# Spreading the expert slot-numbering matmuls and the last expert's selection transposes over the second gate/up chunk, in other PSUM banks

A Trainium2 kernel in raw Bass, reviewed for correctness before it was run.

## The reference

~~~python
import math
import jax, jax.numpy as jnp
from jax import lax
import numpy as np
D_MODEL = 1024
BATCH = 1
SEQ = 128
DEPTH = 1
DEC_BATCH = 1
DEC_SEQ = 256
PAST_LEN = 128
GRID_W = 64
N_HEADS = 8
HEAD_DIM = 64
V_DIM = 2 * HEAD_DIM
AXIS_DIM = HEAD_DIM // 2
ROPE_THETA = 10000.0
N_FOURIER_GROUPS = 4
FOURIER_GROUP = D_MODEL // N_FOURIER_GROUPS
D_FF = 2816
N_EXPERTS = 8
TOP_K = 2
Q_BLOCK = 128
EPS = 1e-6
SUBLN_EPS = 1e-5
N_MOD = 6
LAMBDA_INIT_0 = 0.8 - 0.6 * math.exp(-0.3 * 0)
kernel_name = "hybrid_diffattn_fnet_prefix_diffusion_step"
F32 = jnp.float32
def rmsnorm(x, g, eps=EPS):
    xf = x.astype(F32)
    y = xf * lax.rsqrt(jnp.mean(xf * xf, axis=-1, keepdims=True) + eps)
    return (y * g.astype(F32)).astype(x.dtype)
def adaln(cond, w, b, dtype):
    m = jax.nn.silu(cond.astype(F32)) @ w.astype(F32) + b.astype(F32)
    m = m.reshape(cond.shape[0], 1, N_MOD, D_MODEL).astype(dtype)
    return tuple(m[:, :, i] for i in range(N_MOD))
def modulate(h, shift, scale):
    return h * (1.0 + scale) + shift
def axial_rope_tables(length):
    rows = length // GRID_W
    row = jnp.repeat(jnp.arange(rows), GRID_W).astype(F32)
    col = jnp.tile(jnp.arange(GRID_W), rows).astype(F32)
    inv = 1.0 / (ROPE_THETA ** (jnp.arange(0, AXIS_DIM, 2, dtype=F32) / AXIS_DIM))
    ar = row[:, None] * inv[None, :]
    ac = col[:, None] * inv[None, :]
    ang = jnp.concatenate([ar, ar, ac, ac], axis=-1)
    return jnp.cos(ang), jnp.sin(ang)
def apply_axial_rope(x, cos, sin):
    xf = x.astype(F32)
    hf = AXIS_DIM // 2
    rot = jnp.concatenate([-xf[..., hf:AXIS_DIM], xf[..., :hf],
                           -xf[..., AXIS_DIM + hf:], xf[..., AXIS_DIM:AXIS_DIM + hf]], axis=-1)
    c = cos[:, None, None, :]
    s = sin[:, None, None, :]
    return (xf * c + rot * s).astype(x.dtype)
def diff_lambda(lq1, lk1, lq2, lk2, lambda_init):
    return (jnp.exp(jnp.sum(lq1.astype(F32) * lk1.astype(F32)))
            - jnp.exp(jnp.sum(lq2.astype(F32) * lk2.astype(F32))) + lambda_init)
def diff_project(h, w_qkv):
    b, l, _ = h.shape
    q, k, v = jnp.split(h @ w_qkv, 3, axis=-1)
    return (q.reshape(b, l, N_HEADS, 2, HEAD_DIM),
            k.reshape(b, l, N_HEADS, 2, HEAD_DIM),
            v.reshape(b, l, N_HEADS, V_DIM))
def diff_attend(q, k, v, lam):
    b, lq = q.shape[:2]
    nb = lq // Q_BLOCK
    qb = q.reshape(b, nb, Q_BLOCK, N_HEADS, 2, HEAD_DIM).transpose(1, 0, 2, 3, 4, 5)
    vf = v.astype(F32)
    scale = HEAD_DIM ** -0.5
    def one_block(qblk):
        s = jnp.einsum('bqhmd,bkhmd->bhmqk', qblk, k, preferred_element_type=F32) * scale
        p = jax.nn.softmax(s, axis=-1)
        a = p[:, :, 0] - lam * p[:, :, 1]
        return jnp.einsum('bhqk,bkhe->bqhe', a, vf)
    o = lax.map(one_block, qb)
    return o.transpose(1, 0, 2, 3, 4).reshape(b, lq, N_HEADS, V_DIM).astype(q.dtype)
def diff_out(o, subln_g, w_o, lambda_init):
    b, l = o.shape[:2]
    o = rmsnorm(o, subln_g, SUBLN_EPS) * (1.0 - lambda_init)
    return o.reshape(b, l, N_HEADS * V_DIM) @ w_o
def fourier_mix(h, w_f):
    b, l, d = h.shape
    hg = h.astype(F32).reshape(b, l, N_FOURIER_GROUPS, FOURIER_GROUP)
    f = jnp.fft.fft2(hg, axes=(1, 3), norm='ortho').real
    return f.reshape(b, l, d).astype(h.dtype) @ w_f
def swiglu(h, w_gu, w_down):
    g, u = jnp.split(h @ w_gu, 2, axis=-1)
    return (jax.nn.silu(g) * u) @ w_down
def moe_swiglu(h, w_router, w_gu_e, w_down_e):
    shp = h.shape
    hf = h.reshape(-1, D_MODEL)
    probs = jax.nn.softmax((hf @ w_router).astype(F32), axis=-1)
    topv, topi = lax.top_k(probs, TOP_K)
    topv = topv / jnp.sum(topv, axis=-1, keepdims=True)
    gates = jnp.sum(jax.nn.one_hot(topi, N_EXPERTS, dtype=F32) * topv[..., None], axis=1)
    out = jnp.zeros(hf.shape, F32)
    for e in range(N_EXPERTS):
        out = out + gates[:, e:e + 1] * swiglu(hf, w_gu_e[e], w_down_e[e]).astype(F32)
    return out.reshape(shp).astype(h.dtype)
def setup_inputs(seed: int = 0) -> dict:
    key = jax.random.key(seed)
    ks = iter(jax.random.split(key, 40))
    nrm = lambda shape, s: jax.random.normal(next(ks), shape, F32) * s
    gain = lambda n: 1.0 + 0.02 * jax.random.normal(next(ks), (n,), F32)
    d = D_MODEL
    inv_d = d ** -0.5
    return {
        "x_prompt": nrm((BATCH, SEQ, d), 1.0),
        "x_sample": nrm((DEC_BATCH, DEC_SEQ, d), 1.0),
        "c": nrm((DEC_BATCH, d), 1.0),
        "cache_k_0": nrm((DEC_BATCH, PAST_LEN, N_HEADS, 2 * HEAD_DIM), 1.0),
        "cache_v_0": nrm((DEC_BATCH, PAST_LEN, N_HEADS, V_DIM), 1.0),
        "c_ctx": nrm((d,), 1.0),
        "ada_w_0": nrm((d, N_MOD * d), 0.5 * inv_d),
        "ada_b_0": nrm((N_MOD * d,), 0.02),
        "norm1_g_0": gain(d),
        "norm2_g_0": gain(d),
        "w_qkv_0": nrm((d, 3 * N_HEADS * 2 * HEAD_DIM), inv_d),
        "lambda_q1_0": nrm((HEAD_DIM,), 0.1),
        "lambda_k1_0": nrm((HEAD_DIM,), 0.1),
        "lambda_q2_0": nrm((HEAD_DIM,), 0.1),
        "lambda_k2_0": nrm((HEAD_DIM,), 0.1),
        "subln_g_0": gain(V_DIM),
        "w_o_0": nrm((N_HEADS * V_DIM, d), inv_d),
        "w_gu_0": nrm((d, 2 * D_FF), inv_d),
        "w_down_0": nrm((D_FF, d), D_FF ** -0.5),
        "ada_w_1": nrm((d, N_MOD * d), 0.5 * inv_d),
        "ada_b_1": nrm((N_MOD * d,), 0.02),
        "norm1_g_1": gain(d),
        "norm2_g_1": gain(d),
        "w_fourier_1": nrm((d, d), inv_d),
        "w_router_1": nrm((d, N_EXPERTS), inv_d),
        "w_gu_e_1": nrm((N_EXPERTS, d, 2 * D_FF), inv_d),
        "w_down_e_1": nrm((N_EXPERTS, D_FF, d), D_FF ** -0.5),
        "final_norm_g": gain(d),
    }
def reference(x_prompt, x_sample, c, cache_k_0, cache_v_0, c_ctx,
              ada_w_0, ada_b_0, norm1_g_0, norm2_g_0, w_qkv_0,
              lambda_q1_0, lambda_k1_0, lambda_q2_0, lambda_k2_0, subln_g_0, w_o_0,
              w_gu_0, w_down_0,
              ada_w_1, ada_b_1, norm1_g_1, norm2_g_1, w_fourier_1,
              w_router_1, w_gu_e_1, w_down_e_1,
              final_norm_g):
    lam0 = diff_lambda(lambda_q1_0, lambda_k1_0, lambda_q2_0, lambda_k2_0, LAMBDA_INIT_0)
    x = x_prompt
    bp, lp, _ = x.shape
    s1, sc1, g1, s2, sc2, g2 = adaln(c_ctx[None, :], ada_w_0, ada_b_0, x.dtype)
    h = modulate(rmsnorm(x, norm1_g_0), s1, sc1)
    q, k, v = diff_project(h, w_qkv_0)
    o = diff_attend(q, k, v, lam0)
    x = x + g1 * diff_out(o, subln_g_0, w_o_0, LAMBDA_INIT_0)
    k_ctx_0 = k.reshape(bp, lp, N_HEADS, 2 * HEAD_DIM)
    v_ctx_0 = v
    x = x + g2 * swiglu(modulate(rmsnorm(x, norm2_g_0), s2, sc2), w_gu_0, w_down_0)
    s1, sc1, g1, s2, sc2, g2 = adaln(c_ctx[None, :], ada_w_1, ada_b_1, x.dtype)
    x = x + g1 * fourier_mix(modulate(rmsnorm(x, norm1_g_1), s1, sc1), w_fourier_1)
    x = x + g2 * moe_swiglu(modulate(rmsnorm(x, norm2_g_1), s2, sc2), w_router_1, w_gu_e_1, w_down_e_1)
    y_prompt = rmsnorm(x, final_norm_g)
    x = x_sample
    bs, ls, _ = x.shape
    cos, sin = axial_rope_tables(ls)
    s1, sc1, g1, s2, sc2, g2 = adaln(c, ada_w_0, ada_b_0, x.dtype)
    h = modulate(rmsnorm(x, norm1_g_0), s1, sc1)
    q, k, v = diff_project(h, w_qkv_0)
    q = apply_axial_rope(q, cos, sin)
    k = apply_axial_rope(k, cos, sin)
    pl = cache_k_0.shape[1]
    k_all = jnp.concatenate([k, cache_k_0.reshape(bs, pl, N_HEADS, 2, HEAD_DIM).astype(k.dtype)], axis=1)
    v_all = jnp.concatenate([v, cache_v_0.astype(v.dtype)], axis=1)
    o = diff_attend(q, k_all, v_all, lam0)
    x = x + g1 * diff_out(o, subln_g_0, w_o_0, LAMBDA_INIT_0)
    x = x + g2 * swiglu(modulate(rmsnorm(x, norm2_g_0), s2, sc2), w_gu_0, w_down_0)
    s1, sc1, g1, s2, sc2, g2 = adaln(c, ada_w_1, ada_b_1, x.dtype)
    x = x + g1 * fourier_mix(modulate(rmsnorm(x, norm1_g_1), s1, sc1), w_fourier_1)
    x = x + g2 * moe_swiglu(modulate(rmsnorm(x, norm2_g_1), s2, sc2), w_router_1, w_gu_e_1, w_down_e_1)
    y_sample = rmsnorm(x, final_norm_g)
    return (y_prompt, y_sample, k_ctx_0, v_ctx_0)
_drawn_inputs = setup_inputs
def setup_inputs(seed=0):
    import zlib
    import numpy as np
    out = dict(_drawn_inputs(seed))
    spreads = {}
    factors = {'norm1_g_0': 3.117,
     'norm2_g_0': 5.082,
     'lambda_k1_0': 3.571,
     'lambda_q2_0': 3.299,
     'lambda_k2_0': 4.447,
     'subln_g_0': 8.0,
     'norm1_g_1': 52.994,
     'norm2_g_1': 8.987,
     'final_norm_g': 9.599,
     'cache_k_0': 8.0,
     'cache_v_0': 8.0}
    for name, (base, spread) in spreads.items():
        noise = np.random.default_rng([zlib.crc32(name.encode()), seed]).standard_normal(out[name].shape)
        drawn = base * np.exp(spread * noise) if base else spread * noise
        out[name] = __import__('jax').numpy.asarray(drawn.astype(out[name].dtype))
    for name, factor in factors.items():
        out[name] = (out[name] * factor).astype(out[name].dtype)
    return out
~~~

## The kernel before

This version passed the check below.

Parts that the change does not touch are left out, as marked.

~~~python
from contextlib import ExitStack
import numpy as np
import concourse.bass as bass
from concourse import mybir
F32 = mybir.dt.float32
F32R = mybir.dt.float32r
I32 = mybir.dt.int32
U32 = mybir.dt.uint32
ALU = mybir.AluOpType
ACT = mybir.ActivationFunctionType
AX = mybir.AxisListType
P = 128
D = 1024
KC = D // P
TILES = 3
TOK = TILES * P
COND = (0, 1, 1)
HEADS = 8
HD = 64
D_FF = 2816
N_EXP = 8
FFC = D_FF // 256
EPS = 1e-6
SUBLN_EPS = 1e-5
LAMBDA_INIT = 0.2
SCALE = HD ** -0.5
HALF = 512
UNIT = 2048
RAW = 6
RING = 3
# ... lines 31 to 37 left out
FFN_UNITS = ffn_units()
NU = len(FFN_UNITS)
QKV_UNITS = [("qkv", n, kh) for kh in range(2) for n in range(2)] + [("qkv", n, kh) for n in range(2, 6) for kh in range(2)]
ITEMS = HEADS * TILES
FOLDED = (1, 4)
BY_PE = tuple(g for g in range(1, 6) if g not in FOLDED)
FOLD_QKV = {1: (0,), 2: (1,), 3: (2,), 5: (3,), 7: (4, 5), 9: (6, 7)}
ROPE_AT = {3: 0, 4: 1, 6: 2, 8: 3}
FIRST = 8
SPLIT_WO_AT = (19,)
# ... lines 48 to 75 left out
STREAM = stream_before_experts()
SPLIT_AT = [u for u, it in enumerate(STREAM) if it[0] not in ("ada", "half")]
HALF_AT = [u for u, it in enumerate(STREAM) if it[0] == "half"]
ADA_AT = [u for u, it in enumerate(STREAM) if it[0] == "ada"]
QKV0, WO0 = 0, len(QKV_UNITS)
FFN0 = WO0 + 4
WF0 = FFN0 + NU
MOE0 = WF0 + 4
MOE_U0 = len(STREAM)
EXTRA = (2 * TOK) // (P + 1)
CHUNKS = ((0, 1024), (1024, 1024), (2048, 768))
NC = len(CHUNKS)
RINGM = 4
AHEAD = 3
LAST = N_EXP - 1
TURN_K = 2
TURN_X_K = 5
TURN_LAST_N = 2
LAST_UNITS = 3
def moe_units():
    def gu(e, c):
        return [("gu", e, c, k) for k in range(KC)]
    def down(e, c):
        return [("down", e, c, g) for g in range(CHUNKS[c][1] // 256)]
    out = []
    for e in range(N_EXP):
        out += gu(e, 0)
        if e:
            out += down(e - 1, NC - 1)
        for c in range(1, NC):
            out += gu(e, c) + down(e, c - 1)
    return out + down(LAST, NC - 1)
MU = moe_units()
NM = len(MU)
def last_of(kind, e, c):
    return max(m for m, u in enumerate(MU) if u[:3] == (kind, e, c))
def width(m):
    return 2 * CHUNKS[MU[m][2]][1] if MU[m][0] == "gu" else 2 * D
def build(nc, t):
    with ExitStack() as ctx:
        def sb(name, shape, dt=F32, stack=ctx):
            return stack.enter_context(nc.sbuf_tensor(name, shape, dt))
        def sem(name):
            return ctx.enter_context(nc.semaphore(name))
        ps = ctx.enter_context(nc.psum_tensor("ps", [P, 8, HALF], F32))
# ... lines 121 to 127 left out
        gbc = sb("gbc", [P, 2, D])
        ident = sb("ident", [P, P])
        iota = sb("iota", [P, P])
        tri = sb("tri", [P, P])
# ... lines 132 to 189 left out
        send_f = sb("send_f", [P, N_EXP])
        vals = sb("vals", [P, TILES, N_EXP, 2])
        pick_to = sb("pick_to", [P, N_EXP], I32)
        send_to = sb("send_to", [P, N_EXP], I32)
# ... lines 194 to 265 left out
        def experts(s):
            return (first_or_last(s), rows_or_last(s), sb("et", [P, D], F32, s),
                    sb("ring_hi_more", [P, UNIT], F32R, s), sb("ring_lo_more", [P, UNIT], F32R, s),
                    one_or_other(s),
                    sb("eh", [P, D], F32, s), parts_or_choice(s),
                    sb("sel", [P, 2, TILES, P], F32, s), sb("selx", [P, TILES, P], F32, s),
                    sb("selT", [P, TOK], F32R, s))
        ((rows, acc), (xg, y_rows, y_hi, y_lo, sel_y), et, ring_hi_more, ring_lo_more, (xe, (x_tok, x_hT, x_y)),
         eh, (eh_hi, eh_lo, sel_h), sel, selx, selT) = over(experts)
        last_hi, last_lo = xe[:, (LAST + 1) % 2, 0], xe[:, (LAST + 1) % 2, 1]
        choice = [sel[:, 0], sel[:, 1], sel_y[:, 0], sel_y[:, 1], sel_h[:, 0], sel_h[:, 1], sel_h[:, 2], selx[:]]
        ehi = [ring_hi[:, i, :] for i in range(RING)] + [ring_hi_more[:]]
        elo = [ring_lo[:, i, :] for i in range(RING)] + [ring_lo_more[:]]
        rows_dram = nc.dram_tensor("rows_dram", (TOK, D), F32, kind="Internal").ap()
        gate_dram = nc.dram_tensor("gate_dram", (4, 2, D), F32, kind="Internal").ap()
        acc_dram = nc.dram_tensor("acc_dram", (TOK + P, D), F32, kind="Internal").ap()
# ... lines 282 to 367 left out
        WAVE_BANKS = (4, 2, 0, 4)
        COMB_BANKS = ((6, 7, 0), (1, 2, 3))
        NORMS = ((0, 0, 0, 1, 16), (1, 1, 2, 0, 24), (3, 0, 3, 1, 32), (4, 1, 5, 0, 40))
# ... lines 371 to 473 left out
        def _(pool):
# ... lines 475 to 519 left out
            def further_blocks():
                pool.wait_ge(cnt_ready, 1)
                pool.tensor_scalar(ext[:, 0, :], cnt[:], float(P), None, ALU.is_gt)
                link(pool.tensor_scalar(ext[:, 1, :], cnt[:], float(2 * P), None, ALU.is_gt))
# ... lines 524 to 639 left out
            pool.wait_ge(rows_stored, 16 * TILES)
            pool.wait_ge(idx_ready, 1)
            bring_rows(1)
            further_blocks()
# ... lines 644 to 666 left out
        def _(act):
            act.dma_start(ident[:], t["ident"]).then_inc(ident_loaded, 16)
            row = 0
            for name, n in (("norm1_g_0", 8), ("norm2_g_0", 8), ("norm1_g_1", 8), ("norm2_g_1", 8), ("subln_g_0", 1)):
                act.dma_start(gvecs[row:row + n, :], t[name].rearrange("(k p) -> k p", p=P)).then_inc(gvecs_loaded, 16)
                row += n
            def split_hi(s):
                u = SPLIT_AT[s]
                wait_loaded(act, u)
                if s >= RING:
                    act.wait_ge(unit_used, s - RING + 1)
                act.activation(ring_hi[:, s % RING, :], raw[:, u % RAW, :], ACT.Copy).then_inc(hi_ready, 1)
            def x_ready(n, k):
                if n == 0:
# ... lines 681 to 683 left out
            def norm_rows(n):
# ... lines 685 to 688 left out
                def scaled(k):
                    act.wait_ge(rstd_ready, 3 * n + k + 1)
                    act.activation(xn[:, k, :], x[:, k, :], ACT.Copy, scale=rstd[:, n, k:k + 1]).then_inc(xn_ready, 1)
                square(0)
                square(1)
# ... lines 694 to 711 left out
            def high_part(n, split, k):
                act.wait_ge(h32_ready, 3 * (n + 1) + k + 1)
                act.wait_ge(h32_upper, 3 * (n + 1) + k + 1)
                act.activation(h_hi[:, :, k * P:(k + 1) * P], h32[:, :, k * P:(k + 1) * P],
                               ACT.Copy).then_inc(hhi_ready, 1)
            act.wait_ge(vecsT_sb, 1)
            act.activation(cond_t[:].rearrange("p c k -> p (c k)"), vecsT[:, 0:16], ACT.Tanh,
# ... lines 719 to 722 left out
            for k in range(TILES):
                act.wait_ge(xT_ps, 2 * k + 1)
                act.activation(h32[:, 4:8, k * P:(k + 1) * P], ps[:, k, :].rearrange("p (q n) -> p q n", q=4),
                               ACT.Copy).then_inc(xb_sb, 1)
            split_hi(QKV0)
            def first_high(hf, k):
                act.wait_ge(h32_ready, 3 * hf + k + 1)
                act.wait_ge(h32_upper, 3 * hf + k + 1)
                part = (slice(None), slice(4 * hf, 4 * hf + 4), slice(k * P, (k + 1) * P))
                act.activation(h_hi[part], h32[part], ACT.Copy).then_inc(hhi_ready, 1)
            def first_modulate(hf):
                act.wait_ge(mod_a_ready, hf + 1)
# ... lines 735 to 749 left out
            for s in range(len(QKV_UNITS) + 1):
                if s and s + 2 < len(QKV_UNITS):
                    split_hi(QKV0 + s + 2)
                if s and QKV_UNITS[s - 1][2] == 1:
                    n = QKV_UNITS[s - 1][1]
                    dst = (qbuf, kbuf, v)[n // 2]
                    for k in range(TILES):
# ... lines 757 to 760 left out
                        act.activation(dst[:, k, (n % 2) * HALF:(n % 2 + 1) * HALF],
                                       ps[:, (n % 2) * 3 + k, :], ACT.Copy).then_inc(qkv_sb, 1)
            def exps(i):
                n = P if i % 3 == 0 else TOK
# ... lines 765 to 771 left out
            def map_turned(i):
                n = P if i % 3 == 0 else TOK
                act.wait_ge(aT_ps, i + 1)
                if i >= 2:
                    act.wait_ge(o_ps, i - 1)
                act.activation(aT[:, i % 2, 0:n], ps[:, 4, 0:n], ACT.Copy).then_inc(aT_sb, 1)
            def keys_turned(h):
                act.wait_ge(qkT_ps, h + 1)
                if h >= 2:
                    act.wait_ge(score_ps, 3 * (h - 1))
                act.activation(kT[:, h % 2, :], ps[:, 6, :], ACT.Copy).then_inc(kT_sb, 1)
            keys_turned(0)
            exps(0)
# ... lines 785 to 800 left out
            for k in range(TILES):
                act.wait_ge(xT_ps, 6 + k + 1)
                for q in range(2):
                    ins = act.activation(h_hi[:, 4 * q:4 * q + 4, k * P:(k + 1) * P],
                                         ps[:, 2 * k + q, :].rearrange("p (q n) -> p q n", q=4), ACT.Copy,
                                         scale=sub_g[:, 0:1])
                ins.then_inc(hhi_ready, 1)
# ... lines 808 to 813 left out
            for s in range(NU + 1):
                if s and FFN_UNITS[s - 1][0] == "gu" and FFN_UNITS[s - 1][2] == 1:
# ... lines 816 to 823 left out
                    for j in range(2):
                        act.wait_ge(ffh_ready, 2 * c + j + 1)
                        act.activation(ff_hi[:, c % 2, j, :], hb[:, j, :], ACT.Copy).then_inc(ffhi_ready, 1)
                if s + 2 < NU:
                    split_hi(FFN0 + s + 2)
            norm_rows(2)
            modulate(2, 3, None)
            for k in range(TILES):
                act.wait_ge(dft1_ps, 2 * k + 1)
                act.wait_ge(xT_ps, 3 * 4 + 3)
                for g in range(2):
                    src = ps[:, 2 * k, g * 256:(g + 1) * 256].rearrange("p (u n) -> p u n", u=2)
                    for to, part in turned(src, g):
                        ins = act.activation(waves[:, :, k, g, to], part, ACT.Copy)
                ins.then_inc(dft1_act, 1)
            split_hi(WF0)
            for g in range(5):
                if g < 4:
                    act.wait_ge(dft2_ps, g + 1)
                    if g >= 2:
                        act.wait_ge(ft_sum, g - 1)
                    act.activation(tnh[:, g % 2, :], ps[:, WAVE_BANKS[g], 0:TOK], ACT.Copy).then_inc(ft_even, 1)
                if g:
                    act.wait_ge(ft_sum, g)
                    act.activation(h_hi[:, 2 * g - 2:2 * g, :], h32[:, 2 * g - 2:2 * g, :], ACT.Copy).then_inc(ft_hi, 1)
            split_hi(WF0 + 1)
            split_hi(WF0 + 2)
            split_hi(WF0 + 3)
            def hi(m):
                wait_moe_loaded(act, m)
                w = width(m)
                act.wait_ge(unit_used, MOE0 + max(0, m - RINGM + 1))
                act.activation(ehi[m % RINGM][:, 0:w], raw[:, (MOE_U0 + m) % RAW, 0:w], ACT.Copy).then_inc(hi_ready, 1)
            norm_rows(3)
            modulate(3, 4, None)
# ... lines 859 to 864 left out
            for k in range(TILES):
                act.wait_ge(tokT_ps, 2 * k + 2)
                act.activation(rows[:, k, :].rearrange("p (a n) -> p a n", a=2), ps[:, 2 * k:2 * k + 2, :],
                               ACT.Copy).then_inc(rows_ready, 1)
                act.wait_ge(rows_ready, k + 1)
                act.dma_start(rows_dram[k * P:(k + 1) * P, :], rows[:, k, :]).then_inc(rows_stored, 16)
            def high_xe(e, half, bank):
                act.wait_ge(xe_ps, 2 * e + half + 1)
                act.activation(xe[:, e % 2, 0, 4 * half:4 * half + 4, :],
                               ps[:, bank, :].rearrange("p (k n) -> p k n", k=4), ACT.Copy).then_inc(xe_hi_ready, 1)
            def high_eh(e, c):
                last = (e, c) == (LAST, NC - 1)
                if NC * e + c and not last:
                    act.wait_ge(unit_used, used_by("down", *((e, c - 1) if c else (e - 1, NC - 1))))
                for half in range(2):
                    n = min(4, CHUNKS[c][1] // P - 4 * half)
                    act.wait_ge(ehT_ps, 2 * (NC * e + c) + half + 1)
                    act.activation((last_hi if last else eh_hi)[:, 4 * half:4 * half + n, :],
                                   ps[:, 6 + half, 0:n * P].rearrange("p (s n) -> p s n", s=n),
                                   ACT.Copy).then_inc(eh_hi_ready, 1)
            def tanh_gate(e, c):
                w = CHUNKS[c][1]
# ... lines 887 to 892 left out
            def keep_y(e):
                if e < LAST:
                    act.wait_ge(unit_used, used_by("down", e, NC - 1))
                    if e:
                        act.wait_ge(y_sent, 16 * e)
                    else:
                        act.wait_ge(idx_ready, 1)
                    act.activation(y_rows[:].rearrange("p (a n) -> p a n", a=2), ps[:, 4:6, :], ACT.Copy,
                                   scale=slot_gate[:, e:e + 1]).then_inc(y_sb, 1)
                else:
                    for half in range(2):
                        act.wait_ge(y_half, half + 1)
                        act.activation(y_hi[:, half * HALF:(half + 1) * HALF], ps[:, 4 + half, :], ACT.Copy,
                                       scale=slot_gate[:, e:e + 1]).then_inc(ey_hi_ready, 1)
            for half in range(2):
                high_xe(0, half, half)
            hi(RING - 1)
            for m in range(NM + 1):
                if m:
                    kind, e, c, n = MU[m - 1]
                    if kind == "gu" and n == KC - 1:
                        tanh_gate(e, c)
                        if (e, c) == (0, 0):
                            act.wait_ge(selT_ps, 1)
                            act.activation(selT[:], ps[:, 7, 0:TOK], ACT.Copy).then_inc(selT_sb, 1)
                    if kind == "down" and m == last_of("down", e, c) + 1 and c == NC - 1:
                        keep_y(e)
                if m + AHEAD < NM:
                    if m:
                        hi(m + AHEAD)
                    else:
                        for a in range(RING, AHEAD + 1):
                            hi(a)
                if m == NM:
                    break
                kind, e, c, n = MU[m]
                if kind == "gu" and n == TURN_K and NC * e + c:
                    high_eh(*((e, c - 1) if c else (e - 1, NC - 1)))
                if kind == "gu" and n == TURN_X_K and c == NC - 1 and e < LAST:
                    for half in range(2):
                        high_xe(e + 1, half, 6 + half)
                if kind == "down" and n == TURN_LAST_N and (e, c) == (LAST, NC - 2):
                    high_eh(e, NC - 1)
            act.wait_ge(meta_ready, 1)
            blocks = act.value_load(meta[0:1, EXTRA:EXTRA + 1], min_val=0, max_val=EXTRA)
            with act.If(blocks > 0):
                with act.Fori(0, EXTRA) as b:
                    act.wait_ge(x_selT_ps, b + 1)
                    act.activation(selT[:], ps[:, 2, 0:TOK], ACT.Copy).then_inc(x_selT_sb, 1)
                    act.wait_ge(x_tok_ps, b + 1)
                    act.activation(x_tok[:].rearrange("p (a k) n -> p a (k n)", a=2), ps[:, 0:2, :],
                                   ACT.Copy).then_inc(x_tok_sb, 1)
                    for m, (kind, c, kh) in enumerate(FFN_UNITS):
                        if (kind == "gu" and kh == 1 and c) or (kind == "down" and c == FFC - 1):
                            cc = c - 1 if kind == "gu" else c
                            act.wait_ge(x_hT_ps, FFC * b + cc + 1)
                            act.activation(x_hT[:], ps[:, 0, 0:256].rearrange("p (s n) -> p s n", s=2),
                                           ACT.Copy).then_inc(x_hT_sb, 1)
                        if kind == "gu" and kh == 1:
                            act.wait_ge(x_used, NU * b + m + 1)
                            act.activation(et[:, 0:256], ps[:, 3, 0:256], ACT.Tanh, scale=0.5).then_inc(x_tanh, 1)
                    act.wait_ge(x_used, NU * b + NU)
                    act.activation(x_y[:].rearrange("p (a n) -> p a n", a=2), ps[:, 4:6, :],
                                   ACT.Copy).then_inc(x_y_sb, 1)
                act.wait_ge(x_comb_sb, 6 * EXTRA)
            act.end_ifs()
# ... lines 959 to 970 left out
        def _(dve):
# ... lines 972 to 1322 left out
            dve.wait_ge(ident_loaded, 16)
            link(dve.tensor_tensor_reduce(o_junk[:], ident[:], iota[:], 1.0, 0.0, ALU.mult, ALU.add, pidx[:]))
            for k in range(TILES):
                dve.tensor_scalar(vals[:, k, :, 0], pidx[:].to_broadcast([P, N_EXP]), float(P * k + 1), None, ALU.add)
            dve.tensor_scalar(empty_to[:], pidx[:].to_broadcast([P, N_EXP]), float(TOK + 1), None, ALU.add)
            lo(0)
# ... lines 1329 to 1350 left out
            link(dve.tensor_tensor(gate[:], oh1[:], oh2[:], ALU.add))
            dve.tensor_copy(vals[:, :, :, 1], gate[:])
            dve.tensor_copy(gate_col[:], gate[:, :, LAST])
            link(dve.memset(posm[:, :, N_EXP:], -1.0))
# ... lines 1355 to 1359 left out
            def select(e):
                dve.tensor_tensor(choice[e], iota[:].unsqueeze(1).to_broadcast([P, TILES, P]),
                                  posm[:, :, e:e + 1].to_broadcast([P, TILES, P]), ALU.is_equal).then_inc(sel_ready, 1)
            def low_xe(e, half, bank):
# ... lines 1364 to 1371 left out
                    blocks = slice(4 * half, 4 * half + n)
                    to, high = (last_lo, last_hi) if (e, c) == (LAST, NC - 1) else (eh_lo, eh_hi)
                    dve.tensor_tensor(to[:, blocks, :], ps[:, 6 + half, 0:n * P].rearrange("p (s n) -> p s n", s=n),
                                      high[:, blocks, :].bitcast(F32), ALU.subtract).then_inc(eh_lo_ready, 1)
            def hidden(e, c):
                n, w = NC * e + c, CHUNKS[c][1]
                pair = lambda a: a[:, 0:w].rearrange("p (a n) -> p a n", a=2)
                dve.wait_ge(et_ready, n + 1)
                if n:
                    dve.wait_ge(ehT_ps, 2 * n)
                gate_of, up_of = gate_and_up(c)
                dve.scalar_tensor_tensor(pair(eh), pair(et), 1.0, gate_of,
                                         ALU.add, ALU.mult).then_inc(ea_ready, 1)
                dve.wait_ge(ea_ready, n + 1)
                dve.scalar_tensor_tensor(pair(eh), pair(eh), 0.5, up_of,
                                         ALU.mult, ALU.mult).then_inc(eh_ready, 1)
            dve.wait_ge(acc_zeroed, 64)
            select(0)
            numbers_of = ps[:, 6, 64:80].rearrange("p (e c) -> p e c", c=2)
            lo(1)
            for half in range(2):
                low_xe(0, half, half)
            dve.wait_ge(cnt_ps, 1)
            dve.tensor_copy(cnt[:], ps[:, 6, 96:96 + N_EXP]).then_inc(cnt_ready, 1)
            lo(2)
            def numbers_out():
                dve.wait_ge(idx_ps, N_EXP)
                dve.tensor_scalar(pick_to[:, 1:N_EXP], numbers_of[:, 1:N_EXP, 0], -1.0, 0.0, ALU.add, ALU.max)
                link(dve.scalar_tensor_tensor(send_f[:], numbers_of[:, :, 0], 0.0, empty_to[:], ALU.is_equal, ALU.mult))
                dve.tensor_copy(slot_gate[:], numbers_of[:, :, 1])
                dve.scalar_tensor_tensor(send_to[:], numbers_of[:, :, 0], -1.0, send_f[:], ALU.add, ALU.add).then_inc(idx_ready, 1)
            for m in range(NM + 1):
                if m:
                    kind, e, c, n = MU[m - 1]
                    if kind == "gu" and n == KC - 1:
                        hidden(e, c)
                        if (e, c) == (0, 0):
                            numbers_out()
                    if m == NM:
                        break
                if RING <= m + AHEAD < NM:
                    lo(m + AHEAD)
                if m + 1 < N_EXP:
                    select(m + 1)
                kind, e, c, n = MU[m]
                if kind == "gu" and n == TURN_K and NC * e + c:
                    low_eh(*((e, c - 1) if c else (e - 1, NC - 1)))
                if kind == "gu" and n == TURN_X_K and c == NC - 1 and e < LAST:
                    for half in range(2):
                        low_xe(e + 1, half, 6 + half)
                if kind == "down" and n == TURN_LAST_N and (e, c) == (LAST, NC - 2):
                    low_eh(e, NC - 1)
            def add_to_x(n, count, added):
                k, half = n // 2, n % 2
                cols = slice(half * HALF, (half + 1) * HALF)
                dve.scalar_tensor_tensor(acc[:, k, cols], ps[:, 6 + half, :], gate_col[:, k:k + 1],
                                         gbc[:, COND[k], cols], ALU.mult, ALU.mult).then_inc(x_scaled, 1)
                dve.wait_ge(x_scaled, count)
                dve.tensor_tensor(x[:, k, cols], x[:, k, cols], acc[:, k, cols], ALU.add).then_inc(added, 1)
            def low_y(half):
                cols = slice(half * HALF, (half + 1) * HALF)
                dve.wait_ge(ey_hi_ready, half + 1)
                dve.scalar_tensor_tensor(y_lo[:, cols], ps[:, 4 + half, :], slot_gate[:, LAST:LAST + 1],
                                         y_hi[:, cols].bitcast(F32), ALU.mult, ALU.subtract).then_inc(ey_lo_ready, 1)
# ... lines 1436 to 1494 left out
        def _(pe):
# ... lines 1496 to 1517 left out
            def ada_turn(g):
                pe.wait_ge(mrow_ready, g + 2)
                for q in range(4):
                    ins = pe.transpose(ps[:, 7, q * P:(q + 1) * P], mrow[:, g % 2, q * P:(q + 1) * P], ident[:])
                ins.then_inc(modT_ps, 1)
            pe.wait_ge(ident_loaded, 16)
            pe.wait_ge(cvecs_loaded, 2 * 16)
            pe.transpose(ps[:, 6, 0:16], cvecs[:], ident[0:16, 0:16]).then_inc(vecsT_ps, 1)
            pe.wait_ge(cond_ready, 1)
            def first_unit(hf, n):
# ... lines 1528 to 1537 left out
            def first_turn(hf):
                pe.wait_ge(mrow_ready, hf + 1)
                for q in range(2):
                    at = 256 * hf + q * P
                    ins = pe.transpose(ps[:, 7, q * P:(q + 1) * P], mrow[:, 0, at:at + P], ident[:])
                ins.then_inc(modT_ps, 1)
            first_unit(0, 0)
            pe.wait_ge(gvecs_loaded, 5 * 16)
            pe.transpose(ps[:, 6, 16:49], gvecs[:], ident[0:33, 0:33]).then_inc(vecsT_ps, 1)
            first_unit(0, 1)
            def turn_rows(wait, between=None):
                for k in range(TILES):
# ... lines 1550 to 1552 left out
                    for q in range(KC):
                        ins = pe.transpose(ps[:, 2 * k + q // 4, (q % 4) * P:(q % 4 + 1) * P],
                                           xn[:, k, q * P:(q + 1) * P], ident[:])
                    ins.then_inc(xT_ps, 1)
            def turn_normed(n, between=None):
                turn_rows(lambda k: pe.wait_ge(xn_ready, 2 * n + k + 1) if k < 2 else pe.wait_ge(xn_last, n + 1),
                          between)
            for k in range(TILES):
# ... lines 1561 to 1564 left out
                for q in (4, 5, 6, 7, 0, 1, 2, 3):
                    out = ps[:, k, (q - 4) * P:(q - 3) * P] if q > 3 else ps[:, 3 + q, k * P:(k + 1) * P]
                    ins = pe.transpose(out, xn[:, k, q * P:(q + 1) * P], ident[:])
                    if q in (3, 7):
                        ins.then_inc(xT_ps, 1)
# ... lines 1570 to 1605 left out
            def turn_heads(h):
# ... lines 1607 to 1616 left out
                for k in range(TILES):
                    pe.transpose(ps[:, 5, k * P:(k + 1) * P], qbuf[:, k, cols], ident[:])
                    pe.transpose(ps[:, 6, k * P:(k + 1) * P], kbuf[:, k, cols], ident[:])
                pe.transpose(ps[:, 6, TOK:HALF], gbc[:, 0, cols], ident[:]).then_inc(qkT_ps, 1)
            def scores(i):
                h, k = i // 3, i % 3
# ... lines 1623 to 1632 left out
            def turn_map(i):
# ... lines 1634 to 1636 left out
                for b in range(1 if i % 3 == 0 else 3):
                    ins = pe.transpose(ps[:, 4, b * P:(b + 1) * P], amap[:, i % 2, b * P:(b + 1) * P], ident[:])
                ins.then_inc(aT_ps, 1)
            def values(i):
# ... lines 1641 to 1781 left out
            def turn_back(n):
                for q in range(4):
                    ins = pe.transpose(ps[:, n, q * P:(q + 1) * P],
                                       h32[:, 4 * (n % 2) + q, (n // 2) * P:(n // 2 + 1) * P], ident[:])
                ins.then_inc(tokT_ps, 1)
            for n in range(2 * TILES):
# ... lines 1788 to 1791 left out
                out = ps[:, 6, k * N_EXP:(k + 1) * N_EXP]
                for b in range(k):
                    pe.matmul(out, ones[:].to_broadcast([P, P]), mask[:, b, :], start=(b == 0), stop=False)
                ins = pe.matmul(out, tri[:], mask[:, k, :], start=(k == 0), stop=True)
            ins.then_inc(pos_ps, 1)
            def select_rows():
                pe.wait_ge(rows_ready, TILES)
                pe.wait_ge(sel_ready, 1)
                for half in range(2):
                    for q in range(4):
                        kc = 4 * half + q
                        for k in range(TILES):
                            ins = pe.matmul(ps[:, half, q * P:(q + 1) * P], rows[:, k, kc * P:(kc + 1) * P], choice[0][:, k, :],
                                            start=(k == 0), stop=(k == TILES - 1))
                    ins.then_inc(xe_ps, 1)
            def number_slots(e):
                pe.wait_ge(sel_ready, e + 1)
                for k in range(TILES):
                    ins = pe.matmul(ps[:, 6, 64 + 2 * e:66 + 2 * e], choice[e][:, k, :], vals[:, k, e, :],
                                    start=(k == 0), stop=(k == TILES - 1))
                ins.then_inc(idx_ps, 1)
            def turn_gathered(e, banks):
                pe.wait_ge(xg_loaded, 16 * e)
                for half in range(2):
                    for q in range(4):
                        kc = 4 * half + q
                        ins = pe.transpose(ps[:, banks + half, q * P:(q + 1) * P], xg[:, kc * P:(kc + 1) * P], ident[:])
                    ins.then_inc(xe_ps, 1)
            def turn_hidden(e, c):
                for half in range(2):
                    n = min(4, CHUNKS[c][1] // P - 4 * half)
                    for q in range(n):
                        g, r = (4 * half + q) // 2, q % 2
                        rows_of = eh[:, 256 * g:256 * g + 256].rearrange("p (i s) -> p s i", s=2)[:, r, :]
                        ins = pe.transpose(ps[:, 6 + half, q * P:(q + 1) * P], rows_of, ident[:])
                    ins.then_inc(ehT_ps, 1)
            def bring_back(half):
                if half:
                    pe.wait_ge(acc_loaded, 16)
                    for k in range(TILES):
                        pe.matmul(ps[:, COMB_BANKS[half][k], :], ident[:], acc[:, k, HALF:], start=True, stop=False)
                pe.wait_ge(ey_lo_ready, half + 1)
                for k in range(TILES):
                    for r, part in enumerate((y_hi, y_lo)):
                        ins = pe.matmul(ps[:, COMB_BANKS[half][k], :], selT[:, k * P:(k + 1) * P],
                                        part[:, half * HALF:(half + 1) * HALF], start=(r == 0 and half == 0), stop=(r == 1))
                    ins.then_inc(comb_ps, 1)
            select_rows()
            for k in range(TILES):
                ins = pe.matmul(ps[:, 6, 96:96 + N_EXP], ones[:].to_broadcast([P, P]), mask[:, k, :],
                                start=(k == 0), stop=(k == TILES - 1))
            ins.then_inc(cnt_ps, 1)
            def number_others():
                pe.wait_ge(cnt_ready, 1)
                for e in range(N_EXP):
                    number_slots(e)
                for k in range(TILES):
                    ins = pe.transpose(ps[:, 7, k * P:(k + 1) * P], selx[:, k, :], ident[:])
                ins.then_inc(selT_ps, 1)
            for m in range(NM - LAST_UNITS):
                kind, e, c, n = MU[m]
                before = (e, c - 1) if c else (e - 1, NC - 1)
                if kind == "gu":
                    if n == 0 and c == 0:
                        pe.wait_ge(xe_lo_ready, 2 * e + 2)
                    if n == 0 and (e, c) == (0, 1):
                        number_others()
                    if n == 0 and NC * e + c:
                        pe.wait_ge(eh_ready, NC * e + c)
                    if n == TURN_K and (e, c) == (0, 1):
                        pe.wait_ge(selT_sb, 1)
                        pe.wait_ge(idx_ready, 1)
                    if n == TURN_K and NC * e + c:
                        if c == 2 or (c == 1 and e):
                            pe.wait_ge(eh_lo_ready, 2 * (NC * e + c - 1))
                        elif c == 0:
                            pe.wait_ge(xe_lo_ready, 2 * e + 2)
                        turn_hidden(*before)
                    if n == TURN_X_K and c == NC - 1 and e < LAST:
                        pe.wait_ge(eh_lo_ready, 2 * (NC * e + c))
                        turn_gathered(e + 1, 6)
                    pe.wait_ge(lo_ready, MOE0 + m + 1)
                    for b in range(2 * CHUNKS[c][1] // HALF):
                        w = slice(b * HALF, (b + 1) * HALF)
                        ins = mm3(ps[:, b, :], xe[:, e % 2, 0, n, :], xe[:, e % 2, 1, n, :],
                                  ehi[m % RINGM][:, w], elo[m % RINGM][:, w], n == 0, n == KC - 1)
                else:
                    if n == TURN_LAST_N and (e, c) == (LAST, NC - 2):
                        pe.wait_ge(eh_ready, NC * e + c + 2)
                        turn_hidden(e, c + 1)
                    if n == 0:
                        if c == 0 and e:
                            pe.wait_ge(y_sb, e)
                        pe.wait_ge(eh_lo_ready, 2 * (NC * e + c + 1))
                    pe.wait_ge(lo_ready, MOE0 + m + 1)
                    final = m == last_of("down", e, NC - 1)
                    for r in range(2):
                        for half in range(2):
                            w = slice(r * D + half * HALF, r * D + (half + 1) * HALF)
                            ins = mm3(ps[:, 4 + half, :], eh_hi[:, 2 * n + r, :], eh_lo[:, 2 * n + r, :],
                                      ehi[m % RINGM][:, w], elo[m % RINGM][:, w],
                                      c == 0 and n == 0 and r == 0, final and r == 1)
                ins.then_inc(unit_used, 1)
            pe.wait_ge(eh_lo_ready, 2 * NC * N_EXP)
            for half in range(2):
                for n in range(LAST_UNITS):
                    m = NM - LAST_UNITS + n
                    pe.wait_ge(lo_ready, MOE0 + m + 1)
                    for r in range(2):
                        w = slice(r * D + half * HALF, r * D + (half + 1) * HALF)
                        ins = mm3(ps[:, 4 + half, :], last_hi[:, 2 * n + r, :], last_lo[:, 2 * n + r, :],
                                  ehi[m % RINGM][:, w], elo[m % RINGM][:, w], False, n == LAST_UNITS - 1 and r == 1)
# ... lines 1904 to 1910 left out
            with pe.If(blocks > 0):
                with pe.Fori(0, EXTRA) as b:
                    pe.wait_ge(x_sel, b + 1)
                    for k in range(TILES):
                        ins = pe.transpose(ps[:, 2, k * P:(k + 1) * P], sel[:, 0, k, :], ident[:])
                    ins.then_inc(x_selT_ps, 1)
                    for k in range(TILES):
                        ins = pe.matmul(ps[:, 6, 0:2], sel[:, 0, k, :], vals[:, k, 0, :],
                                        start=(k == 0), stop=(k == TILES - 1))
                    ins.then_inc(x_idx_ps, 1)
                    pe.wait_ge(x_rows_loaded, 16 * b + 16)
                    for q in range(KC):
                        ins = pe.transpose(ps[:, q // 4, (q % 4) * P:(q % 4 + 1) * P], xg[:, q * P:(q + 1) * P], ident[:])
                    ins.then_inc(x_tok_ps, 1)
                    pe.wait_ge(x_tok_sb, b + 1)
                    pe.wait_ge(x_selT_sb, b + 1)
                    def turn_extra(c):
                        pe.wait_ge(x_h, FFC * b + c + 1)
                        for s in range(2):
                            ins = pe.transpose(ps[:, 0, s * P:(s + 1) * P], eh[:, s * P:(s + 1) * P], ident[:])
                        ins.then_inc(x_hT_ps, 1)
                    for m, (kind, c, kh) in enumerate(FFN_UNITS):
# ... lines 1933 to 1952 left out
                    for n in range(6):
                        k, half = n // 2, n % 2
                        if n >= 2:
                            pe.wait_ge(x_comb_sb, 6 * b + n - 1)
                        pe.matmul(ps[:, 6 + n % 2, :], selT[:, k * P:(k + 1) * P].bitcast(F32),
                                  x_y[:, half * HALF:(half + 1) * HALF], start=True, stop=True).then_inc(x_comb_ps, 1)
            pe.end_ifs()
_INS = ["x_prompt", "x_sample", "c", "cache_k_0", "cache_v_0", "c_ctx",
# ... lines 1961 to 1964 left out
_OUTS = [("y_prompt", (1, 128, 1024)), ("y_sample", (1, 256, 1024)),
         ("k_ctx", (1, 128, 8, 128)), ("v_ctx", (1, 128, 8, 128))]
def shape_constants():
# ... lines 1968 to 1970 left out
    col = np.tile(np.arange(64), rows).astype(f)
# ... lines 1972 to 1974 left out
    sign = np.tile(np.repeat([-1.0, 1.0], 16), 2)
# ... lines 1976 to 1980 left out
    return {
        "ident": np.eye(128, dtype=f),
        "lane": (np.arange(128)[:, None] % 32 // 2 == np.arange(6)[None, :]).astype(f),
        "iota": np.tile(np.arange(128, dtype=f), (128, 1)),
# ... lines 1985 to 1991 left out
def kernel(**inputs):
# ... lines 1993 to 1996 left out
    for name, a in list((n, inputs[n]) for n in _INS) + list(shape_constants().items()):
        a = np.ascontiguousarray(a)
        arrays[f"in_{name}"] = a
        args[name] = nc.dram_tensor(f"in_{name}", a.shape, mybir.dt.from_np(a.dtype), kind="ExternalInput").ap()
    for name, shape in _OUTS:
        out = nc.dram_tensor(f"out_{name}", shape, F32, kind="ExternalOutput").ap()
# ... lines 2003 to 2007 left out
~~~

## The change

Numbering all eight experts' slots and transposing the last expert's selection used to be one burst on the tensor engine before the second gate/up chunk of expert 0, and the next turn of the hidden rows waited for it to be evacuated. The change issues two experts' numbering matmuls ahead of each of units 1 to 4 of that chunk and the transposes ahead of unit 5. Results go to PSUM banks 4 and 5, idle until the first down projection. The copies out move to unit 6 on the scalar and vector engines, and the waits for them move to the first down unit, so the tensor engine no longer stalls in mid-chunk.

~~~diff
--- before.py
+++ after.py
@@ -90,8 +90,9 @@
 LAST = N_EXP - 1
 TURN_K = 2
 TURN_X_K = 5
 TURN_LAST_N = 2
+NUMBERS_K = 5
 LAST_UNITS = 3
 def moe_units():
     def gu(e, c):
         return [("gu", e, c, k) for k in range(KC)]
@@ -911,11 +912,8 @@
                 if m:
                     kind, e, c, n = MU[m - 1]
                     if kind == "gu" and n == KC - 1:
                         tanh_gate(e, c)
-                        if (e, c) == (0, 0):
-                            act.wait_ge(selT_ps, 1)
-                            act.activation(selT[:], ps[:, 7, 0:TOK], ACT.Copy).then_inc(selT_sb, 1)
                     if kind == "down" and m == last_of("down", e, c) + 1 and c == NC - 1:
                         keep_y(e)
                 if m + AHEAD < NM:
                     if m:
@@ -925,8 +923,11 @@
                             hi(a)
                 if m == NM:
                     break
                 kind, e, c, n = MU[m]
+                if (kind, e, c, n) == ("gu", 0, 1, NUMBERS_K + 1):
+                    act.wait_ge(selT_ps, 1)
+                    act.activation(selT[:], ps[:, 5, 0:TOK], ACT.Copy).then_inc(selT_sb, 1)
                 if kind == "gu" and n == TURN_K and NC * e + c:
                     high_eh(*((e, c - 1) if c else (e - 1, NC - 1)))
                 if kind == "gu" and n == TURN_X_K and c == NC - 1 and e < LAST:
                     for half in range(2):
@@ -1386,9 +1387,9 @@
                 dve.scalar_tensor_tensor(pair(eh), pair(eh), 0.5, up_of,
                                          ALU.mult, ALU.mult).then_inc(eh_ready, 1)
             dve.wait_ge(acc_zeroed, 64)
             select(0)
-            numbers_of = ps[:, 6, 64:80].rearrange("p (e c) -> p e c", c=2)
+            numbers_of = ps[:, 4, 64:80].rearrange("p (e c) -> p e c", c=2)
             lo(1)
             for half in range(2):
                 low_xe(0, half, half)
             dve.wait_ge(cnt_ps, 1)
@@ -1404,17 +1405,17 @@
                 if m:
                     kind, e, c, n = MU[m - 1]
                     if kind == "gu" and n == KC - 1:
                         hidden(e, c)
-                        if (e, c) == (0, 0):
-                            numbers_out()
                     if m == NM:
                         break
                 if RING <= m + AHEAD < NM:
                     lo(m + AHEAD)
                 if m + 1 < N_EXP:
                     select(m + 1)
                 kind, e, c, n = MU[m]
+                if (kind, e, c, n) == ("gu", 0, 1, NUMBERS_K + 1):
+                    numbers_out()
                 if kind == "gu" and n == TURN_K and NC * e + c:
                     low_eh(*((e, c - 1) if c else (e - 1, NC - 1)))
                 if kind == "gu" and n == TURN_X_K and c == NC - 1 and e < LAST:
                     for half in range(2):
@@ -1806,9 +1807,9 @@
                     ins.then_inc(xe_ps, 1)
             def number_slots(e):
                 pe.wait_ge(sel_ready, e + 1)
                 for k in range(TILES):
-                    ins = pe.matmul(ps[:, 6, 64 + 2 * e:66 + 2 * e], choice[e][:, k, :], vals[:, k, e, :],
+                    ins = pe.matmul(ps[:, 4, 64 + 2 * e:66 + 2 * e], choice[e][:, k, :], vals[:, k, e, :],
                                     start=(k == 0), stop=(k == TILES - 1))
                 ins.then_inc(idx_ps, 1)
             def turn_gathered(e, banks):
                 pe.wait_ge(xg_loaded, 16 * e)
@@ -1840,28 +1841,28 @@
             for k in range(TILES):
                 ins = pe.matmul(ps[:, 6, 96:96 + N_EXP], ones[:].to_broadcast([P, P]), mask[:, k, :],
                                 start=(k == 0), stop=(k == TILES - 1))
             ins.then_inc(cnt_ps, 1)
-            def number_others():
-                pe.wait_ge(cnt_ready, 1)
-                for e in range(N_EXP):
-                    number_slots(e)
-                for k in range(TILES):
-                    ins = pe.transpose(ps[:, 7, k * P:(k + 1) * P], selx[:, k, :], ident[:])
-                ins.then_inc(selT_ps, 1)
+            def number_some(n):
+                if 0 < n < NUMBERS_K:
+                    for e in (2 * n - 2, 2 * n - 1):
+                        number_slots(e)
+                elif n == NUMBERS_K:
+                    for k in range(TILES):
+                        ins = pe.transpose(ps[:, 5, k * P:(k + 1) * P], selx[:, k, :], ident[:])
+                    ins.then_inc(selT_ps, 1)
             for m in range(NM - LAST_UNITS):
                 kind, e, c, n = MU[m]
                 before = (e, c - 1) if c else (e - 1, NC - 1)
                 if kind == "gu":
                     if n == 0 and c == 0:
                         pe.wait_ge(xe_lo_ready, 2 * e + 2)
-                    if n == 0 and (e, c) == (0, 1):
-                        number_others()
+                    if (e, c) == (0, 1):
+                        number_some(n)
                     if n == 0 and NC * e + c:
                         pe.wait_ge(eh_ready, NC * e + c)
                     if n == TURN_K and (e, c) == (0, 1):
-                        pe.wait_ge(selT_sb, 1)
-                        pe.wait_ge(idx_ready, 1)
+                        pe.wait_ge(cnt_ready, 1)
                     if n == TURN_K and NC * e + c:
                         if c == 2 or (c == 1 and e):
                             pe.wait_ge(eh_lo_ready, 2 * (NC * e + c - 1))
                         elif c == 0:
@@ -1881,8 +1882,11 @@
                         turn_hidden(e, c + 1)
                     if n == 0:
                         if c == 0 and e:
                             pe.wait_ge(y_sb, e)
+                        elif c == 0:
+                            pe.wait_ge(selT_sb, 1)
+                            pe.wait_ge(idx_ready, 1)
                         pe.wait_ge(eh_lo_ready, 2 * (NC * e + c + 1))
                     pe.wait_ge(lo_ready, MOE0 + m + 1)
                     final = m == last_of("down", e, NC - 1)
                     for r in range(2):
~~~

## The check

The check is the build for the chip, then a run in the instruction-level simulator with its race detector on. The run must end, and the outputs must be finite and agree with the reference within bounds. The ways it can end:

A. it passes
B. a data race: two accesses to the same memory (SBUF, PSUM or DRAM) that nothing orders, a PSUM bank conflict among them
C. a semaphore race: a wait that different increments can meet, or an increment or clear that is not ordered with a wait and can change what the wait sees
D. deadlock or hang: instructions wait on each other for ever, whether the build finds the cycle, the simulator stops, or the run times out
E. NaN or inf turns up in an output or on the way
F. wrong values: finite, but they differ from the reference by more than the check allows
G. a read of memory that was never written or still holds another tile's data, or an access out of bounds
H. the build refuses the kernel: no space, an operand or instruction that the hardware rules do not allow, or a check of the builder such as low-precision accumulation
I. the chip stops the program with an error

## The review, before the run

**Schedule.** `gu(0,0)` is m=0..7, `gu(0,1)` is m=8..15 and `down(0,0)` starts at m=16. `number_some` therefore issues experts 0,1 at m=9, 2,3 at m=10, 4,5 at m=11 and 6,7 at m=12, then the `selx` transposes at m=13.

**PSUM banks 4 and 5.** They last held the `turn_back` tiles. ACT copied those out, and PE waits `rows_ready, TILES` in `select_rows`. Gate/up units write banks 0..3 at most. The first down unit now waits `selT_sb` and `idx_ready` before writing banks 4 and 5. The numbering groups in bank 4 run one after another, each with its own start flag, so no open group loses its bits. Safe.

**PSUM banks 6 and 7.** `cnt` in bank 6 is read by DVE. PE now waits `cnt_ready, 1` at `TURN_K`, before `turn_hidden(0,0)` writes those banks. Safe.

**Semaphore counts.** `idx_ps` reaches 8 at m=12, and DVE waits for 8 at m=14. `selT_ps` reaches 1 at m=13, and ACT waits at m=14. `hi(17)`, just before that wait on ACT, needs only units through m=13. PE first needs both answers at m=16. There is no cycle. `sel_ready` reaches 8 at DVE's m=6.

**xg, y_rows and sel_y.** The pool waits `idx_ready` before `bring_rows(1)`, and `keep_y(0)` waits `idx_ready` before writing `y_rows`. `idx_ready` still follows all eight `idx_ps` increments, so reads of `choice[2]` and `choice[3]` stay protected.

**sel_h against eh_hi and eh_lo: the doubtful place.** `choice[4..6]` are `sel_h[:, 0..2]`, and `sel_h` comes from `(eh_hi, eh_lo, sel_h)` returned by `parts_or_choice(s)`. That body is left out. The name, and the scattering of `choice` over `sel`, `sel_y`, `sel_h` and `selx`, say that the parts and the selections share bytes. `sel_h` is 3·3·128·4 = 4608 bytes per partition. If `eh_hi` is 8·128·4 = 4096 bytes at the same start, it covers `choice[4]`, `choice[5]` and most of `choice[6]`.

The first writer of `eh_hi` is ACT's `high_eh(0, 0)`. It skips the `unit_used` wait because `NC * e + c` is 0, and waits only `ehT_ps`. In the old version `turn_hidden(0,0)` came after all of `number_others` and after PE's `idx_ready` wait. `ehT_ps` therefore implied that every selection had been read.

Now `turn_hidden(0,0)` runs at m=10, when only experts 0..3 are numbered. Its `ehT_ps` increment releases ACT to write `eh_hi` during unit 10. PE reads `choice[4]` and `choice[5]` at m=11 and `choice[6]` at m=12.

No wait lies between these accesses. PE's intervening waits are `lo_ready` for units 10 and 11, issued by DVE at its m=7 and m=8, before `low_eh(0,0)`. `sel_ready` was satisfied long before. The first PE wait that depends on `eh_hi` is `lo_ready` for unit 14, at m=14.

ACT's write and PE's matmul read are thus unordered on the same SBUF bytes. If the write lands first, the slot numbers of experts 4 to 6 are built from hidden activations. The race detector should object before any value is compared.

The `idx_ready` wait that used to stand at `TURN_K` guarded this overlay as well as the PSUM banks. Its replacement `cnt_ready` covers only bank 6.

**selx and selT.** `selx` is a separate buffer, and `selT` is written once here and used much later. Safe.

**Shapes and numerics.** Slices and dtypes are unchanged apart from the bank index. No new uninitialised read appears.

**Least trust:** `number_slots(4)` to `number_slots(6)` after `turn_hidden(0,0)`, against `high_eh(0, 0)` writing `eh_hi`. Passing requires `sel_h` not to share bytes with the hidden parts.

Chances: A 8%, B 83%, C 1%, D 2%, E 1%, F 4%, G 1%, H 0%, I 0%.

Forecast: B.

## The result

The version failed with a data race.

~~~text
RaceCondition: Single-core race (core 0)
WRITE(eh_hi) without proper synchronization with prior op READ(sel_h) which is PE instruction #3004, but this WRITE is only synchronized with PE instructions through #2987.
Prior Instruction I-9714 :  PE Matmult wait:S[sel_ready]>=5 out=[dt.float32@ps_set+2120:[[4096, 128], [1, 2]]] in=[dt.float32@vals_set+8:[[48, 128], [1, 2]], dt.float32@sel_h_set:[[1152, 128], [1, 128]]] start_tensor_calc=True stop_tensor_calc=False tile_size=(128, 128) tile_position=(0, 0) 
Current Instruction I-2814 : ACT Activation wait:S[ehT_ps]>=1 out=[dt.float32r@eh_hi_set:[[1024, 128], [1, 512]]] in=[dt.float32@ps_set+3072:[[4096, 128], [1, 512]], 0, 1, 0] func=ActivationFunctionType.Copy  update:S[eh_hi_ready]++1
~~~

## The repair

A later version passed the same check. Against the failing version:

~~~diff
--- before.py
+++ after.py
@@ -85,18 +85,19 @@
 EXTRA = (2 * TOK) // (P + 1)
 CHUNKS = ((0, 1024), (1024, 1024), (2048, 768))
 NC = len(CHUNKS)
 RINGM = 4
 AHEAD = 3
 LAST = N_EXP - 1
 TURN_K = 2
 TURN_X_K = 5
 TURN_LAST_N = 2
+NUMBERS_AT = {1: (4, 5, 6), 3: (0, 1, 2), 4: (3, 7)}
 NUMBERS_K = 5
 LAST_UNITS = 3
 def moe_units():
     def gu(e, c):
         return [("gu", e, c, k) for k in range(KC)]
     def down(e, c):
         return [("down", e, c, g) for g in range(CHUNKS[c][1] // 256)]
     out = []
     for e in range(N_EXP):
@@ -1837,22 +1838,21 @@
                         ins = pe.matmul(ps[:, COMB_BANKS[half][k], :], selT[:, k * P:(k + 1) * P],
                                         part[:, half * HALF:(half + 1) * HALF], start=(r == 0 and half == 0), stop=(r == 1))
                     ins.then_inc(comb_ps, 1)
             select_rows()
             for k in range(TILES):
                 ins = pe.matmul(ps[:, 6, 96:96 + N_EXP], ones[:].to_broadcast([P, P]), mask[:, k, :],
                                 start=(k == 0), stop=(k == TILES - 1))
             ins.then_inc(cnt_ps, 1)
             def number_some(n):
-                if 0 < n < NUMBERS_K:
-                    for e in (2 * n - 2, 2 * n - 1):
-                        number_slots(e)
-                elif n == NUMBERS_K:
+                for e in NUMBERS_AT.get(n, ()):
+                    number_slots(e)
+                if n == NUMBERS_K:
                     for k in range(TILES):
                         ins = pe.transpose(ps[:, 5, k * P:(k + 1) * P], selx[:, k, :], ident[:])
                     ins.then_inc(selT_ps, 1)
             for m in range(NM - LAST_UNITS):
                 kind, e, c, n = MU[m]
                 before = (e, c - 1) if c else (e - 1, NC - 1)
                 if kind == "gu":
                     if n == 0 and c == 0:
                         pe.wait_ge(xe_lo_ready, 2 * e + 2)
~~~

## Which parts matter

Each of these was run through the same check:

- only the part of the repair at lines 94 to 94 (from `NUMBERS_K = 5`) of the failing version: failed with a data race, as before

## Why

The fault is an order of reads that the old schedule gave for nothing and the new one lost. `choice[4]`, `choice[5]` and `choice[6]` are `sel_h[:, 0]` to `sel_h[:, 2]`. The tool's message pairs a write of `eh_hi` with a read of `sel_h`, so the two names share bytes.

Before the change, `number_others()` ran whole at n = 0 of chunk (0, 1). `turn_hidden(0, 0)` ran at n = `TURN_K` = 2 on the same engine. ACT's `high_eh(0, 0)` waits for `ehT_ps`, which the transposes of `turn_hidden` raise. Each read of a selection therefore came before the event that let ACT write.

After the change, `number_some(n)` issues `for e in (2 * n - 2, 2 * n - 1)`. That gives experts 0, 1 at n = 1; 2, 3 at n = 2; 4, 5 at n = 3; and 6, 7 at n = 4. `turn_hidden(0, 0)` still runs at n = 2, so experts 4, 5 and 6 are read after the release.

ACT has no other hold. In unit m = 10 it first runs `hi(13)`, whose `unit_used` wait covers units 0 to 9. The `unit_used` wait in `high_eh` is skipped because `NC * e + c` is 0. Only `ehT_ps` remains.

The message matches in each figure:
- The read waits `sel_ready>=5`, which is `number_slots(4)`.
- Its output `ps_set+2120` is 4·512 + 64 + 2·4, so bank 4, expert 4. Its start and stop flags are those of k = 0.
- The write waits `ehT_ps>=1` and reads `ps_set+3072` = 6·512, so it is half 0 of `high_eh(0, 0)`.
- It is ordered behind PE through #2987, and the read is #3004. Between them stand the four transposes of the second half and unit 10's matmuls over four banks. If `mm3` is three matmuls, that is 16 instructions, #2988 to #3003. Its body is left out.

The repair sets `NUMBERS_AT = {1: (4, 5, 6), 3: (0, 1, 2), 4: (3, 7)}` and makes `number_some` loop over `NUMBERS_AT.get(n, ())`. All three readers of `sel_h` now run at n = 1, ahead of `turn_hidden(0, 0)`. The Trainium skill's page "TensorE: Matmul & The Clock Gate" says matmuls start and complete in program order, so the `ehT_ps` increment now implies that these reads are done. This is a cure: no check is bypassed, and the write really comes after the reads.

Experts 0 to 3 and 7 may stay late. Their selections lie in `sel`, `sel_y` and `selx`, not in `sel_h`. The visible uses of the bytes beside `sel_y` are held by `idx_ready`, which still follows all eight `idx_ps` increments in whatever order they come.

The constant alone, line 94, failed with the race as before, since nothing read it. The rewritten loop is what reorders the reads; alone it would name an undefined table (not run). Turning `elif n == NUMBERS_K` into `if` has nothing to do with the cure, because the table has no key 5. The waits, banks 4 and 5 and the evacuations at `NUMBERS_K + 1` are unchanged in the version that passed.

The evidence does not settle the exact byte layout of the overlay. Nor does it show which other pairs would have been reported after the first, such as `choice[6]` against `eh_lo`.

## On a chip

It would be a real hazard on a chip: the Trainium skill's page "Trainium Architecture — The Big Picture" says engines run in parallel and synchronize only through semaphores, and by the code ACT could overwrite `sel_h` with hidden activations before PE reads it. The slot numbers and gates of experts 4 to 6 could then be wrong, and with them `pick_to`, `send_to` and `slot_gate`. This rests on the code and that page; no chip run is shown.

## The review in hindsight

The review named the race, the buffers and the letter. The deciding step was following `choice[4..6]` to `sel_h`, inferring from `(eh_hi, eh_lo, sel_h)` that they share bytes, and then placing the reads at m = 11 and 12 after the `turn_hidden(0,0)` of m = 10. Noting that `high_eh(0, 0)` skips its `unit_used` wait closed the last way out. The message's `sel_ready>=5` and `ehT_ps>=1` are that pair.

One sentence can mislead: "The `idx_ready` wait that used to stand at `TURN_K` guarded this overlay as well as the PSUM banks." For the overlay the wait was not needed. `number_others()` stood earlier in PE's program order, and that alone put the reads before the transposes that raise `ehT_ps`. The repair passes without putting `idx_ready` back at `TURN_K`; it moves the reads of `sel_h` ahead of `turn_hidden(0, 0)` instead. A reader who took the sentence as the remedy and put the wait back at `TURN_K` in the spread schedule would, by the code (not run), make a deadlock: `idx_ready` needs all eight `idx_ps` increments, and PE issues some of the numbering matmuls only after that point.

## What to carry to other kernels

When a burst of reads on one engine is spread over later trips, list every buffer it reads and find what next writes those bytes under any other name. Then check that the semaphore releasing that write is still raised after the last read has finished, since plain program order may have been the only guard. Where only some of the reads touch shared bytes, moving those ahead of the release is a remedy to consider, as in the passing version; the other reads still need their own guards checked.
